# A change to a kernel

A Trainium2 kernel in raw Bass. Each change is traced through the code before it is run; then its result is given, and at the end why.

## The inputs

From the reference program:

~~~python
D_MODEL = 2048
BATCH = 1
SEQ = 1024
DEPTH = 1
DEC_BATCH = 1
DEC_SEQ = 32
PAST_LEN = 512
CHUNK = 64
HEAD_DIM = 64
MIX_WIDTH = D_MODEL
N_HEADS_TOTAL = MIX_WIDTH // HEAD_DIM
H_A = 3 * N_HEADS_TOTAL // 8
H_B = 3 * N_HEADS_TOTAL // 8
H_B_KV = H_B // 3
H_C = N_HEADS_TOTAL - H_A - H_B
W_A = H_A * HEAD_DIM
W_B = H_B * HEAD_DIM
KV_B = H_B_KV * HEAD_DIM
W_C = H_C * HEAD_DIM
SB_BLOCK = 128
WINDOW = 128
B_PREV_CHUNKS = WINDOW // CHUNK
C_PREV_CHUNKS = 8
C_REACH = C_PREV_CHUNKS * CHUNK
REL_CLIP = 128
NORM_EPS = 1e-6
MASK_VALUE = -1e30
SPLIT_SIZES = (W_A, W_A, W_A, W_A, W_B, KV_B, KV_B, W_B, W_C, W_C, W_C, W_C)
D_IN = sum(SPLIT_SIZES)
kernel_name = 'hybrid_streaming_sb_swa_chunkband_step'
_drawn_inputs = setup_inputs
def setup_inputs(seed: int = 0) -> dict:
    key = jax.random.key(seed)
    ks = jax.random.split(key, 14)
    lb, lc = min(WINDOW, PAST_LEN), min(C_REACH, PAST_LEN)
    f32 = jnp.float32
    return {
        'x_prompt': jax.random.normal(ks[0], (BATCH, SEQ, D_MODEL), f32),
        'x_sample': jax.random.normal(ks[1], (DEC_BATCH, DEC_SEQ, D_MODEL), f32),
        'cache_a_k': jax.random.normal(ks[2], (DEPTH, DEC_BATCH, PAST_LEN, H_A, HEAD_DIM), f32),
        'cache_a_v': jax.random.normal(ks[3], (DEPTH, DEC_BATCH, PAST_LEN, H_A, HEAD_DIM), f32),
        'cache_b_k': jax.random.normal(ks[4], (DEPTH, DEC_BATCH, lb, H_B_KV, HEAD_DIM), f32),
        'cache_b_v': jax.random.normal(ks[5], (DEPTH, DEC_BATCH, lb, H_B_KV, HEAD_DIM), f32),
        'cache_c_k': jax.random.normal(ks[6], (DEPTH, DEC_BATCH, lc, H_C, HEAD_DIM), f32),
        'cache_c_v': jax.random.normal(ks[7], (DEPTH, DEC_BATCH, lc, H_C, HEAD_DIM), f32),
        'norm_pre': 1.0 + 0.1 * jax.random.normal(ks[8], (DEPTH, D_MODEL), f32),
        'norm_post': 1.0 + 0.1 * jax.random.normal(ks[9], (DEPTH, D_MODEL), f32),
        'w_in': jax.random.normal(ks[10], (DEPTH, D_MODEL, D_IN), f32) * D_MODEL ** -0.5,
        'w_out': jax.random.normal(ks[11], (DEPTH, MIX_WIDTH, D_MODEL), f32) * MIX_WIDTH ** -0.5,
        'attn_sinks': 0.5 * jax.random.normal(ks[12], (DEPTH, H_B), f32),
        'rel_bias': 0.1 * jax.random.normal(ks[13], (DEPTH, H_C, 2 * REL_CLIP + 1), f32),
    }
def setup_inputs(seed=0):
    import zlib
    import numpy as np
    out = dict(_drawn_inputs(seed))
    spreads = {}
    factors = {'attn_sinks': 6.947, 'rel_bias': 7.318}
    for name, (base, spread) in spreads.items():
        noise = np.random.default_rng([zlib.crc32(name.encode()), seed]).standard_normal(out[name].shape)
        drawn = base * np.exp(spread * noise) if base else spread * noise
        out[name] = jnp.asarray(drawn.astype(out[name].dtype))
    for name, factor in factors.items():
        out[name] = (out[name] * factor).astype(out[name].dtype)
    return out
~~~

## The kernel

This version passes the check below. Parts that the changes do not touch are left out, as marked.

~~~python
from contextlib import ExitStack
import concourse.bass as bass
import numpy as np
from concourse import mybir
F32, F32R, BF16 = mybir.dt.float32, mybir.dt.float32r, mybir.dt.bfloat16
ALU, ACT, AX = mybir.AluOpType, mybir.ActivationFunctionType, mybir.AxisListType
P = 128
D = 2048
KT = D // P
SEQ, DEC, PAST = 1024, 32, 512
TOK = SEQ + DEC
GROUPS = 3
GN = TOK // GROUPS
DH = 64
CHUNK = 64
H_A, H_B, H_BKV, H_C = 12, 12, 4, 8
W_A, W_B, KV_B, W_C = H_A * DH, H_B * DH, H_BKV * DH, H_C * DH
NA, NB, NC = H_A // 2, H_BKV // 2, H_C // 2
REP = H_B // H_BKV
WINDOW, CLIP = 128, 128
EPS = 1e-6
SCALE = DH ** -0.5
NEG = -1e30
E_CAP = 2.0 ** 60
A_Q, A_K, A_V, A_G = 0, W_A, 2 * W_A, 3 * W_A
B_Q = 4 * W_A
B_K, B_V, B_G = B_Q + W_B, B_Q + W_B + KV_B, B_Q + W_B + 2 * KV_B
C_Q = B_G + W_B
C_K, C_V, C_G = C_Q + W_C, C_Q + 2 * W_C, C_Q + 3 * W_C
PIECE = 512
RING = 4
TILES = 4 * NA + (2 + 2 * REP) * NB + 4 * NC
PAIRS = NA + REP * NB + NC
TT = SEQ // P
TR = 7
GATE_PARTS = 8
BQ = 4 * P
def a_steps():
    steps = []
    for j in range(SEQ // BQ):
        for h in range(2):
            for pos, i in enumerate(range(4 * j + 3, -1, -1)):
                steps.append((j, h, i, max(0, P * (i - 4 * j)), pos))
    return steps
A_STEPS = a_steps()
NSTEP_A = len(A_STEPS) + 2
LAST = [i == 0 for _, _, i, _, _ in A_STEPS]
R_BEFORE = [sum(not x for x in LAST[:t]) for t in range(len(LAST) + 1)]
BAND = [(m, h) for m in range(TT + 1) for h in range(2)]
NSTEP_B = len(BAND)
ENDS_A, ENDS_B = (7, 23, 25), (7, 15, 17)
def build(nc, x_prompt, x_sample, cache_a_k, cache_a_v, cache_b_k, cache_b_v, cache_c_k, cache_c_v,
# ... lines 53 to 55 left out
    with ctx:
        def sb(name, shape, dt=F32):
            return ctx.enter_context(nc.sbuf_tensor(name, shape, dt))
        def sem(name):
            return ctx.enter_context(nc.semaphore(name))
# ... lines 61 to 69 left out
        def cut(n):
            at[0] += n
            return arena[:, at[0] - n:at[0]]
        kT = cut(TOK + P - DEC)
        qT, gT, oT = cut(TOK), cut(TOK), cut(TOK)
# ... lines 75 to 84 left out
        wt_buf = [work[:, 512 * i:512 * i + 512] for i in (6, 7)]
        s_buf = [work[:, 640 * i:640 * i + 640] for i in (0, 1, 2)]
        pT_buf = [work[:, 640 * i:640 * i + 640] for i in (3, 4)]
        bias = work[:, 3200:4480].rearrange("p (h c) -> p h c", h=2)
        x_t = [arena[:, 1152 + D * i:1152 + D * i + D] for i in range(3)]
# ... lines 90 to 95 left out
        mask_c = sb("mask_c", [P, 640])
        ident = sb("ident", [P, P])
        neg_tri = sb("neg_tri", [P, P])
        neg_ones = sb("neg_ones", [P, P])
# ... lines 100 to 110 left out
        ps = ctx.enter_context(nc.psum_tensor("ps", [P, 8 * 512], F32))
        def bank(b, n=512, r=P, c=0):
            return ps[0:r, 512 * b + c:512 * b + c + n]
        X = 3
        O_BANK = 7
        Z_BANKS = (3, 4, 5, 6, 0, 1)
        mixed_d = nc.dram_tensor("mixed_scratch", (D, TOK), F32, kind="Internal").ap()
        ext_d = nc.dram_tensor("rel_ext", (H_C, 384), F32, kind="Internal")
        toep_d = nc.dram_tensor("rel_toeplitz", (H_C, P, 2 * P), F32, kind="Internal").ap()
# ... lines 120 to 135 left out
        bias_in, bias_made = sem("bias_in"), sem("bias_made")
        s_ready, s_biased, p_exp, den_made, p_normed = (sem(n) for n in ("s_ready", "s_biased", "p_exp", "den_made", "p_normed"))
        pt_done, pt_out, bpv_done = sem("pt_done"), sem("pt_out"), sem("bpv_done")
        mixed_in = [sem(f"mixed_in{i}") for i in range(4)]
        mx_hi, mx_lo = sem("mx_hi"), sem("mx_lo")
        post_in = [sem("post_in0"), sem("post_in1")]
        y_done, y_sq, y_out = sem("y_done"), sem("y_sq"), sem("y_out")
        yv_sum, yv_var, yv_std, yv_rstd = (sem(n) for n in ("yv_sum", "yv_var", "yv_std", "yv_rstd"))
        res_in = [sem("res_in0"), sem("res_in1")]
        fin_made, y_stored = sem("fin_made"), sem("y_stored")
        w_in_v = w_in[0].rearrange("(k p) c -> p k c", p=P)
        w_out_v = w_out[0].rearrange("(k p) c -> p k c", p=P)
        CONSTS = 9
        passed = {e.engine: sem(f"passed_{n}") for n, e in (("pe", nc.tensor), ("dve", nc.vector), ("pool", nc.gpsimd))}
        def a_tile(i, n):
            return 4 * i + n
        def b_tile(b, n):
            return 4 * NA + (2 + 2 * REP) * b + n
        def c_tile(c, n):
            return 4 * NA + (2 + 2 * REP) * NB + 4 * c + n
        def stored(kind, i, r=0):
            if kind == "a":
                return 16 * i + 1
            if kind == "b":
                return 16 * NA + 32 * (REP * i + r) + 1
            return 16 * NA + 32 * REP * NB + 16 * i + 1
        MIX_ALL = 16 * NA + 32 * REP * NB + 16 * NC + 1
        PARTS = (("a", NA), ("b", NB), ("c", NC))
        def numbers(kind, i):
            if kind == "a":
                return 4 * i, i, i
            if kind == "b":
                return b_tile(i, 0), NA + REP * i, NA + i
            return c_tile(i, 0), NA + REP * NB + i, NA + NB + i
        TOKSETS = ((0, 1, 2, 3), (4, 5, 6, 7, 8))
        NCH = D // PIECE
        END_PIECES, LAST_PIECES = 2, 4
        P3 = 4 * TILES
        def out_count(chunks):
            return sum(len(TOKSETS[c // NCH]) for c in range(chunks))
        block = ctx.enter_context(nc.Block())
        def wait_apart(eng, s, value):
            eng.wait_ge(s, value)
            eng.sem_inc(passed[eng.engine], 1)
        @block.sync
        def _(sp):
            def cols(T, base, halves=None):
                for q in range(4):
                    if not (isinstance(T, int) and T == 0):
                        sp.wait_ge(lo_made, 4 * T + q - 3)
                    dst = w_raw[:, q, :].rearrange("p (k c) -> p k c", k=4)
                    if halves is None:
                        sp.dma_start(dst, w_in_v[:, 4 * q:4 * q + 4, bass.ds(base, P)]).then_inc(raw_in[q], 16)
                    else:
                        for s, b in enumerate(halves):
                            sp.dma_start(dst[:, :, 64 * s:64 * s + 64],
                                         w_in_v[:, 4 * q:4 * q + 4, bass.ds(b, 64)]).then_inc(raw_in[q], 8 * 2)
            def caches(kind, i):
                _, pair, kv = numbers(kind, i)
                if not isinstance(i, int) or kind != "a" or i > 0:
                    sp.wait_ge(o_done, 3 * pair)
                nb = 1 if kind == "b" else 4
                ck, cv = {"a": (cache_a_k, cache_a_v), "b": (cache_b_k, cache_b_v), "c": (cache_c_k, cache_c_v)}[kind]
                for cache, dst, s in ((ck, kc, kc_in), (cv, vc, vc_in)):
                    src = cache[0, 0].rearrange("(b p) h d -> p b (h d)", p=P)
                    sp.dma_start(dst[:, 0:nb, :], src[:, :, bass.ds(P * i, P)]).then_inc(s, 16)
            def store(kind, i, which):
                kvn = numbers(kind, i)[2]
                prompt, sample = {"a": ((ak_p, ak_s), (av_p, av_s)), "b": ((bk_p, bk_s), (bv_p, bv_s)),
                                  "c": ((ck_p, ck_s), (cv_p, cv_s))}[kind][which]
                src, s = ((k_nat, k_stored), (v_nat, v_stored))[which]
                keep = {"a": SEQ, "b": WINDOW, "c": PAST}[kind]
                total = {"a": DEC, "b": WINDOW, "c": PAST}[kind]
                sp.wait_ge(tr_out, TR * kvn + (3, TR)[which])
                sp.dma_start(prompt[0, 0].rearrange("(b p) h d -> p b (h d)", p=P)[:, :, bass.ds(P * i, P)],
                             src[:, (SEQ - keep) // P:8, :]).then_inc(s, 16)
                sp.dma_start(sample[0, 0].rearrange("t h d -> t (h d)")[total - DEC:total, bass.ds(P * i, P)],
                             src[0:DEC, 8, :]).then_inc(s, 16)
            def store_mixed(pair, rows):
                sp.wait_ge(mix_made, 3 * pair + 4)
                n = P // len(rows)
                for s, row in enumerate(rows):
                    sp.dma_start(mixed_d[bass.ds(row, n), :], oT[n * s:n * s + n, :]).then_inc(mix_stored, 16)
            def unit_a(i, nxt):
                caches("a", i)
                cols(a_tile(i, 1), A_V + P * i)
                cols(a_tile(i, 2), A_Q + P * i)
                cols(a_tile(i, 3), A_G + P * i)
                store("a", i, 0)
                nxt()
                store("a", i, 1)
                store_mixed(i, [P * i])
# ... lines 228 to 291 left out
            def out_piece(g, n, k):
                pc = P3 + KT * NCH * g + KT * n + k
                sp.wait_ge(lo_made, pc - 3)
                sp.dma_start(w_raw[:, k % RING, :], w_out_v[:, k, bass.ds(PIECE * n, PIECE)]).then_inc(raw_in[k % RING], 16)
            def mixed_load(k0, k1, s):
                sp.dma_start(act_lo[:, k0:k1, :].bitcast(F32),
                             mixed_d[P * k0:P * k1, :].rearrange("(k p) t -> p k t", p=P)).then_inc(s, 16)
# ... lines 299 to 304 left out
            def gain_chunk(g, n):
                if not (g == 0 and n < 2):
                    sp.wait_ge(y_out, out_count(NCH * g + n - 1))
                sp.dma_start(post_gain[n % 2], norm_post[0, PIECE * n:PIECE * n + PIECE].partition_broadcast(P)).then_inc(post_in[n % 2], 16)
            def residual(g, e):
                if e >= 2:
                    sp.wait_ge(fin_made, e - 1)
                tt, half = divmod(e, 2)
                c = slice(1024 * half, 1024 * half + 1024)
                if tt < TT:
                    sp.dma_start(x_res[g][half], x_prompt[0, P * tt:P * tt + P, c]).then_inc(res_in[half], 16)
                else:
                    sp.dma_start(x_res[g][half][0:DEC, :], x_sample[0, :, c]).then_inc(res_in[half], 16)
# ... lines 318 to 334 left out
            for e in range(halves, 2 * (TT + 1)):
                residual(1, e)
        @block.tensor
        def _(pe):
            mm = nc.tensor.matmul
            def wait_for(s, value, apart):
                if apart:
                    wait_apart(pe, s, value)
                else:
                    pe.wait_ge(s, value)
            def x_tile(t):
                rows = P if t < TT else DEC
                for g in range(4):
                    pe.wait_ge(x_norm, t + 1)
                    if t:
                        pe.wait_ge(x_lo, 4 * t + g - 3)
                    for c in range(4):
                        last = nc.tensor.transpose(bank(X + g, rows, P, rows * c),
                                                   x_t[t % 3][0:rows, P * (4 * g + c):P * (4 * g + c) + P],
                                                   ident[0:rows, 0:rows])
                    last.then_inc(xt_done, 1)
            def product(g, q):
                for kk in range(4):
                    k = 4 * q + kk
                    wh, wl = w_hi[:, q, P * kk:P * kk + P], w_lo[:, q, P * kk:P * kk + P]
                    ah, al = act_hi[:, k, GN * g:GN * g + GN], act_lo[:, k, GN * g:GN * g + GN]
                    mm(bank(g, GN), wh, ah, start=(k == 0), stop=False)
                    mm(bank(g, GN), wh, al, start=False, stop=False)
                    last = mm(bank(g, GN), wl, ah, start=False, stop=(k == KT - 1))
                return last
            def project(T):
                for q in range(4):
                    pe.wait_ge(lo_made, 4 * T + q + 1)
                    for g in range(GROUPS):
                        if q == 0:
                            pe.wait_ge(proj_out, 3 * T + g + 1)
                        last = product(g, q)
                        if q == 3:
                            last.then_inc(proj_done, 1)
                    if q < 3:
                        last.then_inc(piece_used, 1)
            def first_project(g):
                pe.wait_ge(x_lo, 4 * (3 * g + 3))
                pe.wait_ge(proj_out, g + 1)
                for q in range(4):
                    pe.wait_ge(lo_made, q + 1)
                    last = product(g, q)
                    if q == 3:
                        last.then_inc(proj_done, 1)
                    elif g == GROUPS - 1:
                        last.then_inc(piece_used, 1)
# ... lines 386 to 391 left out
            def turn_rows(src, kvn, lot):
                for g in range(3):
                    b = X + g
                    if lot == 4:
                        pe.wait_ge(tr_out, TR * kvn + g + 1)
                    if g < 2:
                        for n in range(4):
                            t = 4 * g + n
                            last = nc.tensor.transpose(bank(b, P, P, P * n), src[:, P * t:P * t + P], ident[:, :])
                    else:
                        last = nc.tensor.transpose(bank(b, P, DEC), src[:, SEQ:TOK], ident[:, :])
                    last.then_inc(tr_done, 1)
            def turn_cache(kvn, nb):
                pe.wait_ge(kc_in, 16 * (kvn + 1))
                for n in range(nb):
                    last = nc.tensor.transpose(bank(X + 3, P, P, P * n), kc[:, n, :], ident[:, :])
                last.then_inc(tr_done, 1)
            def stick_breaking(i, T, pair, kvn):
# ... lines 410 to 412 left out
                def scores(t):
                    zb = Z_BANKS[t % 6]
                    if t == Z_BANKS.index(0):
                        pe.wait_ge(proj_out, 3 * (T + 3) + 6)
                    if t >= 6:
                        pe.wait_ge(w_ready, base + t - 5)
                    if t < len(A_STEPS):
                        j, h, kt, c0, _ = A_STEPS[t]
                        hp = slice(DH * h, DH * h + DH)
                        last = mm(bank(zb, BQ - c0, P, c0), kT[hp, P * kt:P * kt + P], qT[hp, BQ * j + c0:BQ * j + BQ],
                                  start=True, stop=False, skip_group_check=True)
                        if kt >= 4 * j:
                            last = mm(bank(zb, P, P, c0), ident_b[:, :], mask_b[:, :], start=False, stop=False,
                                      skip_group_check=True)
                    else:
                        h = t - len(A_STEPS)
                        hp = slice(DH * h, DH * h + DH)
                        for blk in range(5):
                            keys = kcT[hp, P * blk:P * blk + P] if blk < 4 else kT[hp, SEQ:SEQ + P]
                            mm(bank(zb, DEC, P, DEC * blk), keys, qT[hp, SEQ:TOK], start=(blk == 0), stop=False,
                               skip_group_check=True)
                        last = mm(bank(zb, DEC, P, DEC * 4), ident_b[:, :], mask_b[:, 0:DEC],
                                  start=False, stop=False, skip_group_check=True)
                    last.then_inc(z_ready, 1)
                def suffix(t):
# ... lines 438 to 456 left out
                    last.then_inc(t_done, 1)
                def values(t):
                    pe.wait_ge(w_ready, base + t + 1)
                    wt = wt_buf[t % 2]
                    if t in (0, 8, 24):
                        pe.wait_ge(mix_made, 3 * pair + (0, 8, 24).index(t) + 1)
                    if t < len(A_STEPS):
                        j, h, kt, c0, pos = A_STEPS[t]
                        hp = slice(DH * h, DH * h + DH)
                        last = mm(ps[hp, 512 * O_BANK + c0:512 * O_BANK + BQ], v_nat[:, kt, hp], wt[:, c0:BQ],
                                  start=(pos == 0), stop=(kt == 0), skip_group_check=True)
                    else:
                        h = t - len(A_STEPS)
                        hp = slice(DH * h, DH * h + DH)
                        for blk in range(5):
                            rows = P if blk < 4 else DEC
                            v = vc[:, blk, hp] if blk < 4 else v_nat[0:DEC, 8, hp]
                            last = mm(ps[hp, 512 * O_BANK:512 * O_BANK + DEC], v, wt[0:rows, DEC * blk:DEC * blk + DEC],
                                      start=(blk == 0), stop=(blk == 4), skip_group_check=True)
                    last.then_inc(o_done if t in ENDS_A else pv_done, 1)
                pe.wait_ge(vc_in, 16 * (kvn + 1))
                for t in range(NSTEP_A + 4):
                    if t < NSTEP_A:
                        scores(t)
                    if 0 <= t - 3 < NSTEP_A:
                        suffix(t - 3)
                    if 0 <= t - 4:
                        values(t - 4)
            def band(n, nb, T, pair, kvn):
                pe.wait_ge(proj_out, 3 * T + 6)
                pe.wait_ge(tr_out, TR * kvn + TR)
                pe.wait_ge(vc_in, 16 * (kvn + 1))
                pe.wait_ge(proj_out, 3 * T + 9)
                base = NSTEP_B * n
                nc_keys = P if nb == 2 else 4 * P
                def keys_of(m):
                    return P * min(m + 1, nb)
                def scores(t):
                    m, h = BAND[t]
                    hp = slice(DH * h, DH * h + DH)
                    sb_ = X + 2 * (t % 2)
                    if t >= 2:
                        wait_for(s_biased, base + t - 1, m == TT)
                    if m < TT:
                        nk = keys_of(m)
                        k0 = P * (m + 1) - nk
                        for c in range(0, nk, 512):
                            w = min(512, nk - c)
                            last = mm(bank(sb_, w, P, c), qT[hp, P * m:P * m + P], kT[hp, k0 + c:k0 + c + w],
                                      start=True, stop=True, skip_group_check=True)
                    else:
                        mm(bank(sb_, nc_keys, DEC), qT[hp, SEQ:TOK], kcT[hp, 0:nc_keys], start=True, stop=True,
                           skip_group_check=True)
                        last = mm(bank(sb_, DEC, DEC, nc_keys), qT[hp, SEQ:TOK], kT[hp, SEQ:TOK],
                                  start=(nc_keys == 512), stop=True, skip_group_check=True)
                    last.then_inc(s_ready, 1)
                def turn_p(t):
                    m, h = BAND[t]
                    if t >= 1:
                        pe.wait_ge(pt_out, base + t)
                    wait_for(p_normed, base + t + 1, m == TT)
                    s = s_buf[t % 3]
                    if m < TT:
                        for c in range(keys_of(m) // P):
                            last = nc.tensor.transpose(bank(0, P, P, P * c), s[:, P * c:P * c + P], ident[:, :])
                    else:
                        for c in range(nc_keys // P):
                            nc.tensor.transpose(bank(0, DEC, P, DEC * c), s[0:DEC, P * c:P * c + P], ident[0:DEC, 0:DEC])
                        c = nc_keys // P
                        last = nc.tensor.transpose(bank(0, DEC, DEC, DEC * c), s[0:DEC, nc_keys:nc_keys + DEC],
                                                   ident[0:DEC, 0:DEC])
                    last.then_inc(pt_done, 1)
                def values(t):
                    m, h = BAND[t]
                    hp = slice(DH * h, DH * h + DH)
                    pe.wait_ge(pt_out, base + t + 1)
                    if t in (0, 8, 16):
                        pe.wait_ge(mix_made, 3 * pair + t // 8 + 1)
                    pT = pT_buf[t % 2]
                    if m < TT:
                        nk = keys_of(m) // P
                        out = ps[hp, 512 * O_BANK + P * (m % 4):512 * O_BANK + P * (m % 4) + P]
                        for c in range(nk):
                            last = mm(out, v_nat[:, m + 1 - nk + c, hp], pT[:, P * c:P * c + P],
                                      start=(c == 0), stop=(c == nk - 1), skip_group_check=True)
                    else:
                        out = ps[hp, 512 * O_BANK:512 * O_BANK + DEC]
                        for c in range(nc_keys // P):
                            mm(out, vc[:, c, hp], pT[:, DEC * c:DEC * c + DEC], start=(c == 0), stop=False,
                               skip_group_check=True)
                        c = nc_keys // P
                        last = mm(out, v_nat[0:DEC, 8, hp], pT[0:DEC, DEC * c:DEC * c + DEC], start=False, stop=True,
                                  skip_group_check=True)
                    last.then_inc(o_done if t in ENDS_B else bpv_done, 1)
                pe.wait_ge(proj_out, 3 * T + 9)
                for t in range(NSTEP_B + 3):
                    if t < NSTEP_B:
                        scores(t)
                    if 0 <= t - 2 < NSTEP_B:
                        turn_p(t - 2)
                    if 0 <= t - 3:
                        values(t - 3)
            def key_values(kind, T, kvn):
                project(T + 1)
                pe.wait_ge(proj_out, 3 * T + 6)
                turn_rows(kT, kvn, 0)
                turn_cache(kvn, 1 if kind == "b" else 4)
                project(T + 2)
                pe.wait_ge(proj_out, 3 * (T + 1) + 6)
                turn_rows(oT, kvn, 4)
                project(T + 3)
            with pe.Fori(0, NA) as i:
                T, pair, kvn = numbers("a", i)
                key_values("a", T, kvn)
                stick_breaking(i, T, pair, kvn)
                project(T + 4)
            with pe.Fori(0, NB) as b:
                T, pair, kvn = numbers("b", b)
                key_values("b", T, kvn)
                for r in range(REP):
                    if r:
                        project(T + 2 + 2 * r)
                        project(T + 3 + 2 * r)
                    band(REP * b + r, 2, T + 2 + 2 * r, pair + r, kvn)
                project(T + 2 + 2 * REP)
            def unit_c(c):
                T, pair, kvn = numbers("c", c)
                key_values("c", T, kvn)
                band(REP * NB + c, 5, T + 2, pair, kvn)
            with pe.Fori(0, NC - 1) as c:
                unit_c(c)
                project(4 * NA + (2 + 2 * REP) * NB + 4 * c + 4)
            unit_c(NC - 1)
            pe.wait_ge(mix_made, 3 * PAIRS + 1)
            def out_chunk(g, n, first, last_chunk=False):
                toks = TOKSETS[g]
                ends = LAST_PIECES if last_chunk else END_PIECES
                by_piece = [(k, j) for k in range(KT - ends) for j in range(len(toks))]
                by_tile = [(k, j) for j in range(len(toks)) for k in range(KT - ends, KT)]
                for k, j in by_piece + by_tile:
# ... lines 597 to 600 left out
                    if k == 0 and not first:
                        before = (0, NCH * len(TOKSETS[0]))[g] + len(toks) * n + j - len(toks) + 1
                        if g == 1 and isinstance(n, int) and n == 0:
                            before = min(j + 1, len(TOKSETS[0])) + (NCH - 1) * len(TOKSETS[0])
                        pe.wait_ge(y_out, before)
                    th = act_hi_t[:, TOK * k + P * toks[j]:TOK * k + P * toks[j] + P]
                    tl = act_lo_t[:, TOK * k + P * toks[j]:TOK * k + P * toks[j] + P]
# ... lines 608 to 622 left out
        def _(act):
            fn = nc.scalar.activation
            def x_std_of(t):
                rows = P if t < TT else DEC
                act.wait_ge(x_in[t % 3], 16 * (t // 3 + 1))
                fn(squares_x[0:rows, :], x_t[t % 3][0:rows, :], ACT.Square, accum_out=ssq[0:rows, t:t + 1]).then_inc(x_sq, 1)
                act.wait_ge(x_var, t + 1)
                fn(std_x[0:rows, t % 3:t % 3 + 1], var[0:rows, t:t + 1], ACT.Sqrt).then_inc(x_std, 1)
            def x_high(t):
                rows = P if t < TT else DEC
                for g in range(4):
                    act.wait_ge(xt_done, 4 * t + g + 1)
                    fn(act_hi[:, 4 * g:4 * g + 4, P * t:P * t + rows],
                       bank(X + g, 4 * rows).rearrange("p (k t) -> p k t", k=4), ACT.Copy).then_inc(x_hi, 1)
            x_std_of(0)
            for t in range(TT + 1):
# ... lines 639 to 641 left out
                if t == 1:
                    for q in range(4):
                        act.wait_ge(raw_in[q], 16)
                        fn(w_hi[:, q, :], w_raw[:, q, :], ACT.Copy).then_inc(hi_made, 1)
            def split(T, raw):
                for q in range(4):
                    act.wait_ge(raw_in[q], raw)
                    if q < 3:
                        act.wait_ge(piece_used, 3 * T + q + 1)
                    else:
                        act.wait_ge(proj_done, 3 * T + 3)
                    fn(w_hi[:, q, :], w_raw[:, q, :], ACT.Copy).then_inc(hi_made, 1)
            def rows_out(dst, kvn, lot):
                for g in range(3):
                    act.wait_ge(tr_done, TR * kvn + lot + g + 1)
                    if g < 2:
                        fn(dst[:, 4 * g:4 * g + 4, :], bank(X + g).rearrange("p (b c) -> p b c", b=4),
                           ACT.Copy).then_inc(tr_out, 1)
                    else:
                        fn(dst[0:DEC, 8, :], bank(X + g, P, DEC), ACT.Copy).then_inc(tr_out, 1)
            def keys_out(kind, kvn):
                act.wait_ge(k_stored, 32 * kvn + 1)
                rows_out(k_nat, kvn, 0)
                nb = 1 if kind == "b" else 4
                act.wait_ge(tr_done, TR * kvn + 4)
                fn(kcT[:, 0:P * nb], bank(X + 3, P * nb), ACT.Copy).then_inc(tr_out, 1)
            def values_out(kvn):
                act.wait_ge(v_stored, 32 * kvn + 1)
                rows_out(v_nat, kvn, 4)
            def gate(T, pair, kvn, st):
                act.wait_ge(proj_out, 3 * T + 6)
                act.wait_ge(tr_done, TR * kvn + TR)
                act.wait_ge(mix_stored, st)
                fn(oT[:, :], gT[:, :], ACT.Exp, scale=-1.0).then_inc(gate_exp, 1)
            def values_done(s, ends, steps, n, pair, t):
                if t in ends:
                    act.wait_ge(o_done, 3 * pair + ends.index(t) + 1)
                else:
                    act.wait_ge(s, (steps - 3) * n + sum(x not in ends for x in range(t + 1)))
            def stick_breaking(i, pair, kvn):
                act.wait_ge(k_stored, 32 * kvn + 33)
                base = NSTEP_A * i
                def span(t):
                    return (A_STEPS[t][3], BQ) if t < len(A_STEPS) else (0, 5 * DEC)
                for t in range(NSTEP_A + 3):
                    if t < NSTEP_A:
                        a, b = span(t)
                        act.wait_ge(z_ready, base + t + 1)
                        if t >= 2:
                            act.wait_ge(sp_ready, base + t - 1)
                        fn(e_buf[t % 2][:, a:b], bank(Z_BANKS[t % 6], b - a, P, a), ACT.Exp).then_inc(e_ready, 1)
                    u = t - 1
                    if 0 <= u < NSTEP_A:
                        a, b = span(u)
                        act.wait_ge(e_capped, base + u + 1)
                        fn(e_buf[u % 2][:, a:b], e_buf[u % 2][:, a:b], ACT.Ln, bias=1.0).then_inc(l_ready, 1)
                    u = t - 3
                    if u >= 0:
                        a, b = span(u)
                        act.wait_ge(t_done, base + u + 1)
                        if u >= 2:
                            values_done(pv_done, ENDS_A, NSTEP_A, i, pair, u - 2)
                        fn(wt_buf[u % 2][:, a:b], bank(Z_BANKS[u % 6], b - a, P, a), ACT.Exp).then_inc(w_ready, 1)
            def band(n, nb, pair):
                base = NSTEP_B * n
                ncb = 1 if nb == 2 else 4
                for t in range(NSTEP_B + 2):
                    if t < NSTEP_B:
                        m, h = BAND[t]
                        rows = P if m < TT else DEC
                        nk = P * min(m + 1, nb) if m < TT else P * ncb + DEC
                        act.wait_ge(s_biased, base + t + 1)
                        s = s_buf[t % 3][0:rows, 0:nk + (nb == 2)]
                        fn(s, s, ACT.Exp, bias=neg_max[0:rows, t:t + 1], scale=-1.0,
                           accum_out=row_sum[0:rows, t:t + 1]).then_inc(p_exp, 1)
                    u = t - 2
                    if u >= 0:
                        m, h = BAND[u]
                        act.wait_ge(pt_done, base + u + 1)
                        if u >= 2:
                            values_done(bpv_done, ENDS_B, NSTEP_B, n, pair, u - 2)
                        if m < TT:
                            nk = P * min(m + 1, nb)
                            fn(pT_buf[u % 2][:, 0:nk], bank(0, nk), ACT.Copy).then_inc(pt_out, 1)
                        else:
                            c = DEC * ncb
                            fn(pT_buf[u % 2][:, 0:c], bank(0, c), ACT.Copy)
                            fn(pT_buf[u % 2][0:DEC, c:c + DEC], bank(0, DEC, DEC, c), ACT.Copy).then_inc(pt_out, 1)
            act.preload_act_table_set("natural_log_exp_and_others")
            with act.Fori(0, NA) as i:
                T, pair, kvn = numbers("a", i)
                split(T, 16 * T + 32)
                split(T + 1, 16 * T + 48)
                keys_out("a", kvn)
                split(T + 2, 16 * T + 64)
                values_out(kvn)
                split(T + 3, 16 * T + 80)
                gate(T + 3, pair, kvn, stored("a", i))
                stick_breaking(i, pair, kvn)
            RB = 16 * 4 * NA
            UB = 16 * 2 + 32 * 2 * REP
            with act.Fori(0, NB) as b:
                T, pair, kvn = numbers("b", b)
                raw = RB + UB * b + 16
                split(T, raw + 16)
                split(T + 1, raw + 48)
                keys_out("b", kvn)
                split(T + 2, raw + 80)
                values_out(kvn)
                split(T + 3, raw + 112)
                for r in range(REP):
                    if r:
                        split(T + 2 + 2 * r, raw + 16 + 32 * (2 * r + 2))
                        split(T + 3 + 2 * r, raw + 16 + 32 * (2 * r + 2) + (32 if r < REP - 1 else 16))
                    gate(T + 3 + 2 * r, pair + r, kvn, stored("b", b, r))
                    if r == 0:
                        act.wait_ge(k_stored, 32 * kvn + 33)
                    band(REP * b + r, 2, pair + r)
            RC = RB + UB * NB
            with act.Fori(0, NC) as c:
                T, pair, kvn = numbers("c", c)
                raw = RC + 64 * c + 16
                split(T, raw + 16)
                split(T + 1, raw + 32)
                keys_out("c", kvn)
# ... lines 767 to 773 left out
            def mixed_hi(k):
                act.wait_ge(mixed_in[k // 4], 16 if k < KT - 1 else 32)
                fn(act_hi[:, k, :], act_lo[:, k, :].bitcast(F32), ACT.Copy).then_inc(mx_hi, 1)
            for k in range(4):
                mixed_hi(k)
            def std_of(tt):
                rows = P if tt < TT else DEC
                act.wait_ge(yv_var, tt + 1)
                fn(std_y[0:rows, tt:tt + 1], var_y[0:rows, tt:tt + 1], ACT.Sqrt).then_inc(yv_std, 1)
            def squares(g, n, j):
                rows = P if TOKSETS[g][j] < TT else DEC
                act.wait_ge(y_done, out_count(NCH * g + n) + j + 1)
                fn(y[0:rows, j, PIECE * n:PIECE * n + PIECE], bank(j, 512, rows), ACT.Square,
                   accum_out=ssq_y[0:rows, 4 * TOKSETS[g][j] + n:4 * TOKSETS[g][j] + n + 1]).then_inc(y_sq, 1)
            def next_hi(g, n, k):
                act.wait_ge(raw_in[k % RING], R3 + 16 * (4 * (NCH * g + n) + k // 4) + 32)
                if k < KT - 1:
                    act.wait_ge(piece_used, 3 * TILES + (KT - 1) * (NCH * g + n) + k + 1)
                else:
                    act.wait_ge(y_done, out_count(NCH * g + n + 1))
                fn(w_hi[:, k % RING, :], w_raw[:, k % RING, :], ACT.Copy).then_inc(hi_made, 1)
            for g in (0, 1):
                for n in range(NCH):
# ... lines 797 to 820 left out
        def _(dve):
# ... lines 822 to 832 left out
            def refined_rstd(r, var_, s, n):
                t = newton[0:r.shape[0], :]
                v.reciprocal(r, r).then_inc(s, 1)
                dve.wait_ge(s, 4 * n + 1)
                v.scalar_tensor_tensor(t, r, var_, r, ALU.mult, ALU.mult).then_inc(s, 1)
                dve.wait_ge(s, 4 * n + 2)
                v.tensor_scalar(t, t, -0.5, 1.5, ALU.mult, ALU.add).then_inc(s, 1)
                dve.wait_ge(s, 4 * n + 3)
                v.tensor_tensor(r, r, t, ALU.mult).then_inc(s, 1)
                dve.wait_ge(s, 4 * n + 4)
            def x_scale(t):
                rows = P if t < TT else DEC
                r, var_ = std_x[0:rows, t % 3:t % 3 + 1], var[0:rows, t:t + 1]
                dve.wait_ge(x_sq, t + 1)
                v.tensor_scalar(var_, ssq[0:rows, t:t + 1], 1.0 / D, EPS, ALU.mult, ALU.add).then_inc(x_var, 1)
                dve.wait_ge(x_std, t + 1)
                refined_rstd(r, var_, x_rstd, t)
                v.scalar_tensor_tensor(x_t[t % 3][0:rows, :], x_t[t % 3][0:rows, :], r, pre_gain[0:rows, :],
                                       ALU.mult, ALU.mult).then_inc(x_norm, 1)
            def x_low(t):
                rows = P if t < TT else DEC
                for g in range(4):
                    dve.wait_ge(x_hi, 4 * t + g + 1)
                    v.tensor_tensor(act_lo[:, 4 * g:4 * g + 4, P * t:P * t + rows],
                                    bank(X + g, 4 * rows).rearrange("p (k t) -> p k t", k=4),
                                    act_hi[:, 4 * g:4 * g + 4, P * t:P * t + rows].bitcast(F32),
                                    ALU.subtract).then_inc(x_lo, 1)
            def low(pc, q):
                dve.wait_ge(hi_made, pc + 1)
                v.tensor_tensor(w_lo[:, q, :], w_raw[:, q, :], w_hi[:, q, :].bitcast(F32), ALU.subtract).then_inc(lo_made, 1)
# ... lines 863 to 870 left out
            def tile(T, dst, scale=None):
                for q in range(4):
                    if q == 3:
                        for g in range(GROUPS):
                            dve.wait_ge(proj_done, 3 * T + g + 1)
                            d = dst[:, GN * g:GN * g + GN]
                            if scale is None:
                                v.tensor_copy(d, bank(g, GN)).then_inc(proj_out, 1)
                            else:
                                v.tensor_scalar(d, bank(g, GN), scale, None, ALU.mult).then_inc(proj_out, 1)
                    low(4 * T + 4 + q, q)
            def make_gate(pair, c):
                part = slice(TOK // GATE_PARTS * c, TOK // GATE_PARTS * (c + 1))
                made = 3 * GATE_PARTS * pair + 3 * c
                dve.wait_ge(gate_exp, pair + 1)
                v.tensor_scalar(oT[:, part], oT[:, part], 1.0, None, ALU.add).then_inc(gate_made, 1)
                dve.wait_ge(gate_made, made + 1)
                v.reciprocal(oT[:, part], oT[:, part]).then_inc(gate_made, 1)
                dve.wait_ge(gate_made, made + 2)
                v.tensor_tensor(gT[:, part], gT[:, part], oT[:, part], ALU.mult).then_inc(gate_made, 1)
            def mix(pair, n):
                a, b = (0, BQ, SEQ)[n], (BQ, SEQ, TOK)[n]
                dve.wait_ge(o_done, 3 * pair + n + 1)
                dve.wait_ge(gate_made, 3 * GATE_PARTS * pair + 3 * -(-b * GATE_PARTS // TOK))
                v.tensor_tensor(oT[:, a:b], bank(O_BANK, b - a), gT[:, a:b], ALU.mult).then_inc(mix_made, 1)
            def stick_breaking(i, pair):
                base = NSTEP_A * i
                def span(t):
                    return (A_STEPS[t][3], BQ) if t < len(A_STEPS) else (0, 5 * DEC)
                for t in range(NSTEP_A + 1):
                    if t == 12:
                        mix(pair, 0)
                    if t < NSTEP_A:
                        a, b = span(t)
                        dve.wait_ge(e_ready, base + t + 1)
                        v.tensor_scalar(e_buf[t % 2][:, a:b], e_buf[t % 2][:, a:b], E_CAP, None, ALU.min).then_inc(e_capped, 1)
                    if 0 <= t - 2 < GATE_PARTS:
                        make_gate(pair, t - 2)
                    u = t - 1
                    if u >= 0:
                        a, b = span(u)
                        dve.wait_ge(l_ready, base + u + 1)
                        if u >= 3:
                            dve.wait_ge(t_done, base + u - 2)
                            dve.wait_ge(r_ready, R_BEFORE[-1] * i + R_BEFORE[min(u - 2, len(A_STEPS))])
                        v.tensor_tensor(sp_buf[u % 3][:, a:b], bank(Z_BANKS[u % 6], b - a, P, a), e_buf[u % 2][:, a:b],
                                        ALU.max).then_inc(sp_ready, 1)
                mix(pair, 1)
                mix(pair, 2)
            def band(n, nb, pair):
                base = NSTEP_B * n
                ncb = 1 if nb == 2 else 4
                for t in range(NSTEP_B + 1):
                    if t == 11:
                        mix(pair, 0)
                    if t < NSTEP_B:
                        m, h = BAND[t]
                        rows = P if m < TT else DEC
                        nk = P * min(m + 1, nb) if m < TT else P * ncb + DEC
                        a = P * nb - nk if m < TT else 0
                        if t == 0:
                            dve.wait_ge(bias_made, n + 1)
                        if t >= 3:
                            dve.wait_ge(pt_done, base + t - 2)
                        wait_apart(dve, s_ready, base + t + 1)
                        if nb == 2:
                            v.tensor_copy(s_buf[t % 3][0:rows, nk:nk + 1], neg_sink[0:rows, h:h + 1])
                        v.tensor_tensor_reduce(out=s_buf[t % 3][0:rows, 0:nk], in0=bank(X + 2 * (t % 2), nk, rows),
                                               in1=bias[0:rows, h, a:a + nk], scale=-1.0,
                                               scalar=neg_sink[0:rows, h:h + 1] if nb == 2 else -NEG,
                                               op0=ALU.add, op1=ALU.min, accum_out=neg_max[0:rows, t:t + 1]).then_inc(s_biased, 1)
                    if 0 <= t - 2 < GATE_PARTS:
                        make_gate(pair, t - 2)
                    u = t - 1
                    if u >= 0:
                        m, h = BAND[u]
                        rows = P if m < TT else DEC
                        nk = P * min(m + 1, nb) if m < TT else P * ncb + DEC
                        dve.wait_ge(p_exp, base + u + 1)
                        r = rden[0:rows, u:u + 1]
                        v.reciprocal(r, row_sum[0:rows, u:u + 1]).then_inc(den_made, 1)
                        dve.wait_ge(den_made, base + u + 1)
                        s = s_buf[u % 3][0:rows, 0:nk]
                        v.tensor_scalar(s, s, r, None, ALU.mult).then_inc(p_normed, 1)
                mix(pair, 1)
                mix(pair, 2)
            with dve.Fori(0, NA) as i:
                T, pair, kvn = numbers("a", i)
                tile(T, kT)
                dve.wait_ge(mix_stored, stored("a", i))
                tile(T + 1, oT)
                tile(T + 2, qT, SCALE)
                tile(T + 3, gT)
                stick_breaking(i, pair)
            with dve.Fori(0, NB) as b:
                T, pair, kvn = numbers("b", b)
                tile(T, kT)
                dve.wait_ge(mix_stored, stored("b", b))
                tile(T + 1, oT)
                for r in range(REP):
                    tile(T + 2 + 2 * r, qT, SCALE)
                    tile(T + 3 + 2 * r, gT)
                    dve.wait_ge(bias_in, 64 * (REP * b + r + 1))
                    v.tensor_scalar(neg_sink[:, :], sink_in[:, :], -1.0, None, ALU.mult).then_inc(bias_made, 1)
                    if r == 0:
# ... lines 976 to 991 left out
            def mixed_lo(k):
                dve.wait_ge(mx_hi, k + 1)
                v.tensor_tensor(act_lo[:, k, :], act_lo[:, k, :].bitcast(F32), act_hi[:, k, :].bitcast(F32),
                                ALU.subtract).then_inc(mx_lo, 1)
            for k in range(4):
                mixed_lo(k)
            def rows_of(tt):
                return P if tt < TT else DEC
            def with_gain(g, n, j):
                rows = rows_of(TOKSETS[g][j])
                dve.wait_ge(post_in[n % 2], 16 * (2 * g + n // 2 + 1))
                dve.wait_ge(y_sq, out_count(NCH * g + n) + j + 1)
                v.tensor_tensor(y[0:rows, j, PIECE * n:PIECE * n + PIECE], bank(j, 512, rows),
                                post_gain[n % 2][0:rows, :], ALU.mult).then_inc(y_out, 1)
            def variance(tt):
                vy = var_y[0:rows_of(tt), tt:tt + 1]
                v.tensor_reduce(vy, ssq_y[0:rows_of(tt), 4 * tt:4 * tt + 4], AX.X, ALU.add).then_inc(yv_sum, 1)
                dve.wait_ge(yv_sum, tt + 1)
                v.tensor_scalar(vy, vy, 1.0 / D, EPS, ALU.mult, ALU.add).then_inc(yv_var, 1)
            def finish(g, j, half):
                tt = TOKSETS[g][j]
                rows = rows_of(tt)
                sy = std_y[0:rows, tt:tt + 1]
                if half == 0:
                    dve.wait_ge(yv_std, tt + 1)
                    refined_rstd(sy, var_y[0:rows, tt:tt + 1], yv_rstd, tt)
                c = slice(1024 * half, 1024 * half + 1024)
                dve.wait_ge(y_out, out_count(NCH * (g + 1) - 1) + j + 1)
                dve.wait_ge(res_in[half], 16 * (tt + 1))
                v.scalar_tensor_tensor(y[0:rows, j, c], y[0:rows, j, c], sy, x_res[g][half][0:rows, :],
                                       ALU.mult, ALU.add).then_inc(fin_made, 1)
# ... lines 1023 to 1052 left out
        def _(pool):
            gp = nc.gpsimd
            gp.dma_start(tab, rel_bias[0]).then_inc(rel_in, 16)
            gp.memset(ident[:, :], 0.0).then_inc(consts, 1)
            gp.memset(ident_b[:, :], 0.0).then_inc(consts, 1)
            gp.memset(neg_tri[:, :], -1.0).then_inc(consts, 1)
            gp.memset(mask_b[:, :], NEG).then_inc(consts, 1)
            gp.memset(neg_ones[:, :], -1.0).then_inc(consts, 1)
            pool.wait_ge(consts, 5)
            for m in (ident, ident_b):
                gp.affine_select(out=m[:, :], in_=m[:, :], compare_op=ALU.not_equal, fill=1.0, base=0,
                                 pattern=[[-1, P]], channel_multiplier=1).then_inc(consts, 1)
# ... lines 1065 to 1111 left out
def alibi_table():
    def geometric(m):
        start = 2.0 ** (-8.0 / m)
        return [start ** (i + 1) for i in range(m)]
    c = 2 ** int(np.floor(np.log2(H_B)))
    slopes = np.asarray(geometric(c) + geometric(2 * c)[0::2][:H_B - c], np.float32)
    q, k = np.arange(P)[:, None], np.arange(2 * P)[None] - P
    dc = q // CHUNK - k // CHUNK
    seen = (dc >= 0) & (dc <= WINDOW // CHUNK)
    dist = np.abs(q - k).astype(np.float32)
    return np.where(seen[None], -slopes[:, None, None] * dist[None], np.float32(NEG)).astype(np.float32)
_INS = ['x_prompt', 'x_sample', 'cache_a_k', 'cache_a_v', 'cache_b_k', 'cache_b_v', 'cache_c_k', 'cache_c_v',
        'norm_pre', 'norm_post', 'w_in', 'w_out', 'attn_sinks', 'rel_bias']
_OUTS = [(1, SEQ, D), (1, DEC, D), (1, 1, SEQ, H_A, DH), (1, 1, SEQ, H_A, DH), (1, 1, DEC, H_A, DH), (1, 1, DEC, H_A, DH),
         (1, 1, WINDOW, H_BKV, DH), (1, 1, WINDOW, H_BKV, DH), (1, 1, WINDOW, H_BKV, DH), (1, 1, WINDOW, H_BKV, DH),
         (1, 1, PAST, H_C, DH), (1, 1, PAST, H_C, DH), (1, 1, PAST, H_C, DH), (1, 1, PAST, H_C, DH)]
def kernel(**inputs):
# ... lines 1129 to 1132 left out
    for name in _INS + ['alibi']:
        a = alibi_table() if name == 'alibi' else np.ascontiguousarray(inputs[name])
        arrays[f"in_{name}_dram"] = a
        args.append(nc.dram_tensor(f"in_{name}_dram", a.shape, mybir.dt.from_np(a.dtype), kind="ExternalInput").ap())
    for i, shape in enumerate(_OUTS):
        args.append(nc.dram_tensor(f"out_{i}_dram", shape, F32, kind="ExternalOutput").ap())
    build(nc, *args)
    r = _run(nc, [arrays], core_ids=[0])
    return tuple(r.results[0][f"out_{i}_dram"] for i in range(len(_OUTS)))
~~~

## The check

Each version is built for the chip and then run in the instruction-level simulator with its race detector on. The run must end, and the outputs must be finite and agree with the reference within bounds. A version can fail by a data race, a semaphore race, a deadlock, NaN or inf, wrong values, a read of memory that it has not written, or a refusal by the build. The simulator fills memory that was never written with NaN and refuses most reads of bytes that still belong to an earlier tile.

## Change 1, to the kernel above

~~~diff
--- before.py
+++ after.py
@@ -173,6 +173,10 @@
         P3 = 4 * TILES
         def out_count(chunks):
             return sum(len(TOKSETS[c // NCH]) for c in range(chunks))
+        def score_bank(nb, t):
+            return (X + t % 4, 4) if nb == 2 else (X + 2 * (t % 2), 2)
+        def turned(t, n, r=P, c=0):
+            return ps[0:r, 768 * (t % 2) + c:768 * (t % 2) + c + n]
         block = ctx.enter_context(nc.Block())
         def wait_apart(eng, s, value):
             eng.wait_ge(s, value)
@@ -494,9 +498,9 @@
                 def scores(t):
                     m, h = BAND[t]
                     hp = slice(DH * h, DH * h + DH)
-                    sb_ = X + 2 * (t % 2)
-                    if t >= 2:
-                        wait_for(s_biased, base + t - 1, m == TT)
+                    sb_, before = score_bank(nb, t)
+                    if t >= before:
+                        wait_for(s_biased, base + t - before + 1, m == TT)
                     if m < TT:
                         nk = keys_of(m)
                         k0 = P * (m + 1) - nk
@@ -512,18 +516,18 @@
                     last.then_inc(s_ready, 1)
                 def turn_p(t):
                     m, h = BAND[t]
-                    if t >= 1:
-                        pe.wait_ge(pt_out, base + t)
+                    if t >= 2:
+                        pe.wait_ge(pt_out, base + t - 1)
                     wait_for(p_normed, base + t + 1, m == TT)
                     s = s_buf[t % 3]
                     if m < TT:
                         for c in range(keys_of(m) // P):
-                            last = nc.tensor.transpose(bank(0, P, P, P * c), s[:, P * c:P * c + P], ident[:, :])
+                            last = nc.tensor.transpose(turned(t, P, P, P * c), s[:, P * c:P * c + P], ident[:, :])
                     else:
                         for c in range(nc_keys // P):
-                            nc.tensor.transpose(bank(0, DEC, P, DEC * c), s[0:DEC, P * c:P * c + P], ident[0:DEC, 0:DEC])
+                            nc.tensor.transpose(turned(t, DEC, P, DEC * c), s[0:DEC, P * c:P * c + P], ident[0:DEC, 0:DEC])
                         c = nc_keys // P
-                        last = nc.tensor.transpose(bank(0, DEC, DEC, DEC * c), s[0:DEC, nc_keys:nc_keys + DEC],
+                        last = nc.tensor.transpose(turned(t, DEC, DEC, DEC * c), s[0:DEC, nc_keys:nc_keys + DEC],
                                                    ident[0:DEC, 0:DEC])
                     last.then_inc(pt_done, 1)
                 def values(t):
@@ -549,13 +553,13 @@
                                   skip_group_check=True)
                     last.then_inc(o_done if t in ENDS_B else bpv_done, 1)
                 pe.wait_ge(proj_out, 3 * T + 9)
-                for t in range(NSTEP_B + 3):
+                for t in range(NSTEP_B + 4):
                     if t < NSTEP_B:
                         scores(t)
                     if 0 <= t - 2 < NSTEP_B:
                         turn_p(t - 2)
-                    if 0 <= t - 3:
-                        values(t - 3)
+                    if 0 <= t - 4:
+                        values(t - 4)
             def key_values(kind, T, kvn):
                 project(T + 1)
                 pe.wait_ge(proj_out, 3 * T + 6)
@@ -722,11 +726,11 @@
                             values_done(bpv_done, ENDS_B, NSTEP_B, n, pair, u - 2)
                         if m < TT:
                             nk = P * min(m + 1, nb)
-                            fn(pT_buf[u % 2][:, 0:nk], bank(0, nk), ACT.Copy).then_inc(pt_out, 1)
+                            fn(pT_buf[u % 2][:, 0:nk], turned(u, nk), ACT.Copy).then_inc(pt_out, 1)
                         else:
                             c = DEC * ncb
-                            fn(pT_buf[u % 2][:, 0:c], bank(0, c), ACT.Copy)
-                            fn(pT_buf[u % 2][0:DEC, c:c + DEC], bank(0, DEC, DEC, c), ACT.Copy).then_inc(pt_out, 1)
+                            fn(pT_buf[u % 2][:, 0:c], turned(u, c), ACT.Copy)
+                            fn(pT_buf[u % 2][0:DEC, c:c + DEC], turned(u, DEC, DEC, c), ACT.Copy).then_inc(pt_out, 1)
             act.preload_act_table_set("natural_log_exp_and_others")
             with act.Fori(0, NA) as i:
                 T, pair, kvn = numbers("a", i)
@@ -921,7 +925,7 @@
                 base = NSTEP_B * n
                 ncb = 1 if nb == 2 else 4
                 for t in range(NSTEP_B + 1):
-                    if t == 11:
+                    if t == 12:
                         mix(pair, 0)
                     if t < NSTEP_B:
                         m, h = BAND[t]
@@ -935,7 +939,7 @@
                         wait_apart(dve, s_ready, base + t + 1)
                         if nb == 2:
                             v.tensor_copy(s_buf[t % 3][0:rows, nk:nk + 1], neg_sink[0:rows, h:h + 1])
-                        v.tensor_tensor_reduce(out=s_buf[t % 3][0:rows, 0:nk], in0=bank(X + 2 * (t % 2), nk, rows),
+                        v.tensor_tensor_reduce(out=s_buf[t % 3][0:rows, 0:nk], in0=bank(score_bank(nb, t)[0], nk, rows),
                                                in1=bias[0:rows, h, a:a + nk], scale=-1.0,
                                                scalar=neg_sink[0:rows, h:h + 1] if nb == 2 else -NEG,
                                                op0=ALU.add, op1=ALU.min, accum_out=neg_max[0:rows, t:t + 1]).then_inc(s_biased, 1)
~~~

### Trace

1. Hunks in order.
- New helpers: `score_bank` gives bank `X + t % 4` (3..6) and lag 4 for `nb == 2`, and the old bank and lag 2 for `nb == 5`. `turned` gives PSUM columns from `768 * (t % 2)`.
- PE `scores`: bank and `s_biased` wait come from `score_bank`.
- PE `turn_p`: `pt_out` wait goes from `base + t` to `base + t - 1`; transposes write `turned(t, ...)`.
- PE band loop: 22 trips, `values(t - 4)`.
- ACT band: copies into `pT_buf` read `turned(u, ...)`.
- DVE band: `mix(pair, 0)` moves to `t == 12`.
- DVE band: the reduce reads `score_bank(nb, t)[0]`.

2. Score banks, `nb == 2`. `nk` is 128, 256, or 160 for the sample, so each step fits one bank. Steps 0..4 use banks 3, 4, 5, 6, 3. `scores(4)` waits `s_biased >= base + 1`, the reduce of step 0; `scores(17)` (bank 4) waits `base + 14`, the reduce of step 13, also bank 4. Steps 0..3 rely on the previous band: its `values(17)` followed `pt_out`, `pt_done`, `p_normed` of step 17, which follows all reduces. The key transposes in these banks are covered by `pe.wait_ge(tr_out, TR * kvn + TR)`. PE and DVE call the same helper, so writer and reader agree. For `nb == 5` the wait is `base + t - 1` as before.

3. Where does `turned` lie? A bank is 512 fp32 columns. Bank 0 is columns 0..511, bank 1 is 512..1023, bank 2 is 1024..1535. Even steps start at column 0, odd steps at 768. The widest end is 768 + 640 = 1408, below bank 3 at 1536. Each 128-column transpose starts at a multiple of 128 and stays inside one bank. Bank 2 is newly used; the projection's last read of it is counted in `pe.wait_ge(proj_out, 3 * T + 9)`: with the offset of 3 seen in `proj_out, 3 * T + 6`, that is all three groups of tile T + 1, the gate tile.

4. Reuse of the same bytes. `turn_p(t)` overwrites what step t - 2 left, and waits `pt_out >= base + t - 1`, the copy of step t - 2. For t = 2 that is `base + 1`; for t = 17, `base + 16`, the copy of step 15. For the sample steps ACT issues two copies with the increment on the second, a structure the change leaves intact on a FIFO queue. Byte reuse is ordered.

5. Do the two buffers share a bank while both are live? The old wait kept `turn_p(t)` behind the copy of step t - 1. The new one does not.
- `nb == 2`: even steps use columns 0..255 (bank 0), odd steps 768..1023 (bank 1). Separate banks.
- `nb == 5`: `keys_of(m) = 128 * min(m + 1, 5)`. Steps 0..7 (m ≤ 3): even at most 0..511, bank 0 only; odd from 768, banks 1 and 2. Separate.
- m = 4, step 8: 640 keys, columns 0..639, so bank 0 and columns 512..639 of bank 1. Step 9: columns 768..1407, banks 1 and 2. Both touch bank 1 on all 128 partitions.

6. First overlap, `turn_p(8)` against the copy of step 7. `turn_p(8)` waits `pt_out >= base + 7` (copy of step 6) and `p_normed >= base + 9`. ACT reads step 7 from columns 768..1279 in trip t = 9, after Exp(9). `p_normed` of step 8 needs only `p_exp >= base + 9`, Exp(8), issued in ACT trip 8 before the copy of step 6. On the PE, `turn_p(8)` is in trip 10; before it stand `values(5)` in trip 9 (`pt_out >= base + 6`) and `scores(10)` (`s_biased >= base + 9`, the reduce of step 8). That reduce is in DVE trip 8; DVE waits up to `p_normed(8)` reach only Exp(8) and PE events. None reaches the copy of step 7. So `transpose(turned(8, P, P, 512), ...)`, a write to bank 1, is unordered with `fn(pT_buf[1][:, 0:512], turned(7, 512), ACT.Copy)`, a read of bank 1.

7. The same for `turn_p(9)`: it writes 768..1023 in bank 1 after `pt_out >= base + 8` (copy of step 7), while the copy of step 8 reads columns 0..639, released by `pt_done >= base + 9` and `values(6)`, as the PE moves on. `values(6)` in trip 10 waits only `pt_out >= base + 7`. The pattern repeats through step 15, and `turn_p` of the sample step 17 (768..927) is safe since step 16 reads 0..159; step 16 writes bank 0 only while step 15 reads banks 1 and 2. The Trainium skill, page "PSUM — Partial Sum Buffer", states that two engines on one bank and quadrant at once collide even at disjoint columns, and that guards must go by bank, not address. The missing order is in the program itself, in every C unit.

8. Deadlock from the later `values`? PE trip t: `scores(t)`, `turn_p(t - 2)`, `values(t - 4)`. The ACT copy of step u waits `pt_done(u)` (PE trip u + 2) and `values(u - 2)` (also trip u + 2, after the turn). PE's `turn_p(u + 1)` in trip u + 3 needs copy u - 1, whose needs ended in trip u + 1; `values(u - 2)` needs copy u - 2. ACT's Exp(t + 1) follows copy t - 2, done after PE trip t; `turn_p(t - 1)` in trip t + 1 needs only Exp(t - 1) and copy t - 3 of ACT. No cycle.

9. `mix(pair, 0)` at the top of DVE trip 12 needs `o_done` from `values(7)`, PE trip 11. That trip needs `s_biased` of step 9 or 7 and `p_normed(9)`, made in DVE trip 10. `values(8)` in PE trip 12 waits `mix_made >= 3 * pair + 2`, that mix; earlier in trip 12 the PE needs `s_biased(10)` and `p_normed(10)`, DVE trips 10 and 11, both before the mix. Gate parts run in trips 2..9. `values(16)` in PE trip 20 waits for `mix(pair, 1)`, which follows DVE trip 18 and needs `values(15)` in trip 19; DVE trip 18 needs Exp(17), behind copy 14, done after PE trip 16. The loop ends with `values(17)` at t = 21. All waits can be met.

10. `pT_buf[u % 2]` is still guarded by `values_done(..., u - 2)`, and `s_buf` by `pt_done >= base + t - 2`. After the band, `project` writes banks 0..2 behind `values(17)`, which waited for the last copy. Parts of `unit_c` on other engines are left out; the printed `band` functions carry the finding. Semaphore counts are unchanged.

11. Weighing. The A and B units show no fault, and no deadlock or wrong index was found. The one fault is the shared bank 1 in the C units, from step 8 on, where 640-column buffers at columns 0 and 768 both reach into it with only a lag-2 wait. The bytes are disjoint, so a check tracking only addresses would let it through, but the check counts PSUM bank conflicts. The forecast is a data race on bank 1 between a PE transpose and an ACT copy in the first C unit.

Verdict before the run: it fails with a data race (chance of passing: 17 in 100).

### Result

The version failed with a data race.

~~~text
PsumBankConflict: PSUM bank conflict (core 0): PE WRITE(ps) and the earlier Activation READ(ps) both use PSUM bank 1, partitions 0-31, and nothing orders them: the earlier instruction is Activation instruction #1024 and engine PE is only synchronized with Activation instructions through #1022.
Prior Instruction I-9376 : ACT Activation wait:S[bpv_done]>=R[Activation_tmp_9373] out=[dt.float32@arena_set+9568:[[11616, 128], [1, 512]]] in=[dt.float32@ps_set+768:[[4096, 128], [1, 512]], 0, 1, 0] func=ActivationFunctionType.Copy  update:S[pt_out]++1
Current Instruction I-5371 :  PE Matmult out=[dt.float32@ps_set+512:[[4096, 128], [1, 128]]] in=[dt.float32@ident_set:[[128, 128], [1, 128]], dt.float32@arena_set+8800:[[11616, 128], [1, 128]]] start_tensor_calc=True stop_tensor_calc=True is_transpose=True tile_size=(128, 128) tile_position=(0, 0)  update:S[pt_done]++1
~~~

## Trying a fix

Step 6 found it: the read at `ps_set+768`, 512 columns, is Activation #1024, step 7's copy; the write at `ps_set+512` is step 8's fifth transpose. PE knows Activation only through #1022. A lag-one `pt_out` wait is needed wherever 640 keys reach bank 1.

~~~diff
--- before.py
+++ after.py
@@ -517,6 +517,7 @@
                 def turn_p(t):
                     m, h = BAND[t]
-                    if t >= 2:
-                        pe.wait_ge(pt_out, base + t - 1)
+                    lag = 1 if m < TT and keys_of(m) > 512 else 2
+                    if t >= lag:
+                        pe.wait_ge(pt_out, base + t - lag + 1)
                     wait_for(p_normed, base + t + 1, m == TT)
                     s = s_buf[t % 3]
~~~

Steps 8 to 15 of each C band now wait for the preceding copy, so bank 1 has one user; every other step keeps lag two in separate banks. The copy of step t - 1 needs only `values(t - 3)`, one PE trip earlier, and reduces from earlier DVE trips, so no cycle appears; `mix(pair, 0)` still follows `values(7)`. The remaining risk is a second fault hidden behind the first, likely in a left-out line. Chance of passing: 88 in 100.

The patched version passed the check.

The run confirms that the wait closes the fault, and no second one appears; the patched version was not run on a chip. The patch cures it: C steps 8 to 15 give up the turn's overlap with the preceding copy; other steps keep lag two. The forecast's "needs only `values(t - 3)`" is false: that copy also waits `pt_done` of step t - 1, likewise from the previous PE trip.

## Why change 1 failed

The rule is per bank and quadrant, not per byte. The Trainium skill, page "PSUM — Partial Sum Buffer", states that two engines on one bank and quadrant at once collide even at disjoint columns, with an error status and mostly wrong reads. On a chip the results would be harmed whenever the two overlap (not run). Before the change, `pe.wait_ge(pt_out, base + t)` held each turn from step 1 on behind the previous step's copy.

The trace in hindsight. The forecast of the trace was right, and steps 5, 6 and 7 decide the case. The result bears out what step 11 said of the check: it tracks banks, not only addresses. The failing run did not reach the later conflicts of step 7, from `turn_p(9)` on; the patched version orders them with the same lag-one wait. It keeps the score banks, `values(t - 4)` and the mix at `t == 12`, and it passed with them. Step 10 noted that lines of the C units on other engines are left out. The calls of `band` on ACT and DVE are among them, and the 512-column copy in the message bears out the one on ACT.

To carry over. When a PSUM buffer is doubled and its reuse wait is relaxed by one step, list the banks that each buffer spans at each step. Where two steps that the relaxed wait lets overlap reach one bank and quadrant from two engines, those accesses must be ordered, by a wait or a chain of waits, even at disjoint columns.
